# A change to a kernel

A Trainium2 kernel in raw Bass. Each change is traced through the code before it is run; then its result is given, and at the end why.

## The inputs

From the reference program:

~~~python
D_MODEL = 1024
BATCH = 1
SEQ = 512
DEPTH = 2
DEC_BATCH = 8
DEC_SEQ = 16
PAST_LEN = 512
CHUNK = 64
MIX_WIDTH = D_MODEL
RET_HEADS = 4
RET_HEAD_DIM = 64
RET_WIDTH = RET_HEADS * RET_HEAD_DIM
FOX_HEADS = 8
FOX_HEAD_DIM = 64
FOX_WIDTH = FOX_HEADS * FOX_HEAD_DIM
CONV_DIM = MIX_WIDTH - RET_WIDTH - FOX_WIDTH
CONV_W = 3
FFN_CONV_W = 3
D_FF = 256 * ((8 * D_MODEL // 3 + 255) // 256)
FOX_QBLOCK = 128
ROPE_BASE = 10000.0
NORM_EPS = 1e-6
PROJ_SIZES = (RET_WIDTH,) * 4 + (FOX_WIDTH,) * 3 + (FOX_HEADS,) + (CONV_DIM,) * 3
PROJ_DIM = sum(PROJ_SIZES)
kernel_name = "hybrid_streaming_retention_fox_conv"
_drawn_inputs = setup_inputs
def setup_inputs(seed: int = 0) -> dict:
    key = jax.random.key(seed)
    ks = jax.random.split(key, 24)
    f32 = jnp.float32
    nrm = lambda k, shape, sc: jax.random.normal(k, shape, f32) * sc
    return {
        "x_prompt": nrm(ks[0], (BATCH, SEQ, D_MODEL), 1.0),
        "x_sample": nrm(ks[1], (DEC_BATCH, DEC_SEQ, D_MODEL), 1.0),
        "cache_fox_k": nrm(ks[2], (DEPTH, DEC_BATCH, PAST_LEN, FOX_HEADS, FOX_HEAD_DIM), 1.0),
        "cache_fox_v": nrm(ks[3], (DEPTH, DEC_BATCH, PAST_LEN, FOX_HEADS, FOX_HEAD_DIM), 1.0),
        "cache_fox_logf": jax.nn.log_sigmoid(jax.random.uniform(ks[4], (DEPTH, DEC_BATCH, PAST_LEN, FOX_HEADS), f32, 1.0, 6.0)),
        "state_ret": nrm(ks[5], (DEPTH, DEC_BATCH, RET_HEADS, RET_HEAD_DIM, RET_HEAD_DIM), 0.3),
        "state_conv": nrm(ks[6], (DEPTH, DEC_BATCH, CONV_W - 1, CONV_DIM), 1.0),
        "state_ffn_conv": nrm(ks[7], (DEPTH, DEC_BATCH, FFN_CONV_W - 1, D_FF), 1.0),
        "norm_mix": 1.0 + nrm(ks[8], (DEPTH, D_MODEL), 0.02),
        "w_in": nrm(ks[9], (DEPTH, D_MODEL, PROJ_DIM), D_MODEL ** -0.5),
        "ret_gn_gain": 1.0 + nrm(ks[10], (DEPTH, RET_WIDTH), 0.02),
        "fox_q_gain": 1.0 + nrm(ks[11], (DEPTH, FOX_HEADS, FOX_HEAD_DIM), 0.02),
        "fox_k_gain": 1.0 + nrm(ks[12], (DEPTH, FOX_HEADS, FOX_HEAD_DIM), 0.02),
        "fox_f_bias": jax.random.uniform(ks[13], (DEPTH, FOX_HEADS), f32, 1.0, 6.0),
        "conv_w": nrm(ks[14], (DEPTH, CONV_W, CONV_DIM), CONV_W ** -0.5),
        "w_out": nrm(ks[15], (DEPTH, MIX_WIDTH, D_MODEL), MIX_WIDTH ** -0.5),
        "norm_ffn": 1.0 + nrm(ks[16], (DEPTH, D_MODEL), 0.02),
        "w_gate": nrm(ks[17], (DEPTH, D_MODEL, D_FF), D_MODEL ** -0.5),
        "w_up": nrm(ks[18], (DEPTH, D_MODEL, D_FF), D_MODEL ** -0.5),
        "ffn_conv_w": nrm(ks[19], (DEPTH, FFN_CONV_W, D_FF), FFN_CONV_W ** -0.5),
        "w_down": nrm(ks[20], (DEPTH, D_FF, D_MODEL), D_FF ** -0.5),
    }
def setup_inputs(seed=0):
    import zlib
    import numpy as np
    out = dict(_drawn_inputs(seed))
    spreads = {}
    factors = {'ret_gn_gain': 6.532, 'fox_q_gain': 8.0, 'fox_k_gain': 2.873}
    for name, (base, spread) in spreads.items():
        noise = np.random.default_rng([zlib.crc32(name.encode()), seed]).standard_normal(out[name].shape)
        drawn = base * np.exp(spread * noise) if base else spread * noise
        out[name] = __import__('jax').numpy.asarray(drawn.astype(out[name].dtype))
    for name, factor in factors.items():
        out[name] = (out[name] * factor).astype(out[name].dtype)
    return out
~~~

## The kernel

This version passes the check below. Parts that the changes do not touch are left out, as marked.

~~~python
from contextlib import ExitStack
import numpy as np
import concourse.bass as bass
from concourse import mybir
F32 = mybir.dt.float32
F32R = mybir.dt.float32r
BF16 = mybir.dt.bfloat16
ACT = mybir.ActivationFunctionType
ALU = mybir.AluOpType
X = mybir.AxisListType.X
P = 128
D = 1024
KT = D // P
SEQ, NB, NS, PAST = 512, 8, 16, 512
NTOK = SEQ + NB * NS
# ... lines 16 to 19 left out
RH, HD, FH = 4, 64, 8
# ... lines 21 to 27 left out
HALF = NTOK // 2
PADDED = 2 + SEQ + NB * (NS + 2)
# ... lines 30 to 47 left out
for _name, _n in (("ident", P), ("tri", 896), ("cs", TT * 64), ("kdec", TT * RH), ("qdec", 2 * P), ("g16", 2),
                  ("tris", P), ("bmask", NB), ("seen", NS), ("fsum", FH)):
# ... lines 50 to 52 left out
def tables():
# ... lines 54 to 59 left out
    put("ident", np.eye(P))
    pos = np.stack([t * P + p for t in range(TP)] + [PAST + p % NS], 1)
# ... lines 62 to 64 left out
    left = np.stack([SEQ - 1 - (t * P + p) for t in range(TP)] + [NS - 1 - p % NS], 1)
    put("kdec", gamma[None, None, :] ** left[:, :, None] * HD ** -0.5)
    par = p // HD
    put("qdec", np.stack([gamma[2 * hp + par][:, None] ** (p[None, :] % NS + 1) for hp in range(2)], 1))
    put("g16", np.stack([gamma[2 * hp + par] ** NS for hp in range(2)], 1))
    put("tri", (np.arange(896)[None, :] - 384) >= p[:, None])
    same = (p[:, None] // NS) == (p[None, :] // NS)
    put("tris", same & (p[:, None] <= p[None, :]))
    b8 = np.arange(NB)
    put("bmask", (p // NS)[:, None] == b8[None, :])
    put("seen", np.where(np.arange(NS)[None, :] <= p[:, None] % NS, 0.0, NEG))
# ... lines 76 to 87 left out
class Banks:
# ... lines 89 to 107 left out
    def count(self, key, l, it):
        bank, before, per = self.jobs[key]
        v = l * self.n[bank] + (before + 1)
        return v if per is None else v + it * per[bank]
    def bank(self, key):
        return self.jobs[key][0]
    def wait_room(self, eng, key, l, it=None):
        eng.wait_ge(self.free[self.bank(key)], self.count(key, l, it))
    def wait_full_before(self, eng, key, l, it=None):
        eng.wait_ge(self.full[self.bank(key)], self.count(key, l, it) - 1)
    def wait_full(self, eng, key, l, it=None):
        eng.wait_ge(self.full[self.bank(key)], self.count(key, l, it))
    def wait_taken(self, eng, key, l, it=None):
# ... lines 121 to 153 left out
WINO_OUT = {"a1": (0, 0), "b1": (0, 0), "c1": (1, 1), "a3": (1, 1), "a2": (0, 1), "c2": (0, 1), "a4": (1, 0)}
# ... lines 155 to 257 left out
def token_pieces(half):
    return [(0, HALF, 0)] if half == 0 else [(0, SEQ - HALF, HALF), (SEQ - HALF, HALF, None)]
def build(nc, a):
    with ExitStack() as ctx:
        sems = {}
        def sem(name):
            sems[name] = ctx.enter_context(nc.semaphore(name))
            return sems[name]
# ... lines 266 to 291 left out
        def K(name):
            o, n = CONST[name]
            return const[:, o:o + n]
# ... lines 295 to 305 left out
        bnew = own("bnew", [P, NB, NS])
# ... lines 307 to 314 left out
        (fqg, fkg, gng, t2f, qbd, ncp, _, hs0, ncl) = region(
# ... lines 316 to 318 left out
            [("by_qbd", [P, 2, P], F32), ("hs0", [P, PAST], F32R), ("ncl", [P, PAST], F32R)])
        (gains, os_, nch) = region(
            [("gains", [P, D], F32)],
            [("os", [P, 4, P], F32), ("nch", [P, PAST], F32R)])
# ... lines 323 to 365 left out
        heads = (hs0, hs1)
# ... lines 367 to 381 left out
            src = gains[:, :] if kind == "u" and j == 1 else raw[:, s, :]
            return src.rearrange("p (k f c) -> p f k c", k=4, f=2)[:, f]
        SS, VAR, RS = 0, 8, 16
        FSS, FVAR, FRS = (32, 176), (80, 224), (128, 272)
        GS, GM, GQ, GV, GR = 320, 340, 360, 380, 400
        NM, RSUM, REC = 420, 452, 484
        SB = 516
        def col(c, n=1, rows_=P):
            return small[0:rows_, c:c + n]
        ident_in = sem("ident_in")
        consts_in = sem("consts_in")
        masks_in = sem("masks_in")
        x_in = [sem(f"x_in{t}") for t in range(TT)]
        y_stored = sem("y_stored")
        pool_const = sem("pool_const")
        raw_in = [sem(f"raw_in{i}") for i in range(SLOTS)]
        up1_in = sem("up1_in")
        hi_split = sem("hi_split")
        lo_split = sem("lo_split")
        slab_used = sem("slab_used")
        taps_in = sem("taps_in")
        gains_in = sem("gains_in")
        gains_spread = sem("gains_spread")
        gains_second = sem("gains_second")
        xn_half = sem("xn_half")
        foxg_in = sem("foxg_in")
        lc_in = sem("lc_in")
        dec_in = sem("dec_in")
        s0_in = sem("s0_in")
        k_in = [sem(f"k_in{i}") for i in range(5)]
        v_in = [sem(f"v_in{i}") for i in range(4)]
        x_done = sem("x_done")
        sumsq = sem("sumsq")
        rstd = sem("rstd")
        xn_ready = sem("xn_ready")
        h_hi = sem("h_hi")
        fl_z = sem("fl_z")
        fl_e = sem("fl_e")
        lf_ready = sem("lf_ready")
        lcd_ready = sem("lcd_ready")
        ncc_ready = sem("ncc_ready")
        nc_ready = sem("nc_ready")
# ... lines 424 to 429 stand in the diff
        sexp = sem("sexp")
        lexp_ready = sem("lexp_ready")
        vm_used = sem("vm_used")
        rot_ready = sem("rot_ready")
        kw_ready = sem("kw_ready")
        silu_ready = sem("silu_ready")
        gs_ready = sem("gs_ready")
        qw_ready = sem("qw_ready")
        vm_ready = sem("vm_ready")
        s_new = sem("s_new")
        gn_d = sem("gn_d")
        gn_sq = sem("gn_sq")
        gn_v = sem("gn_v")
        gn_r = sem("gn_r")
        oret = sem("oret")
        fsq = sem("fsq")
        fss = sem("fss")
        frs = sem("frs")
        fn_ready = sem("fn_ready")
        k_stored = [sem(f"k_stored{i}") for i in range(2)]
        stores = sem("stores")
        hist_u = sem("hist_u")
        u_ready = sem("u_ready")
        cat_hi = sem("cat_hi")
        h_full = sem("h_full")
        cat_lo = sem("cat_lo")
        pnorm = sem("pnorm")
        q_ready = sem("q_ready")
        smax = sem("smax")
        u_last = sem("u_last")
        gpad_hist = sem("gpad_hist")
        gconv = sem("gconv")
        gsilu = sem("gsilu")
        gu_hi = sem("gu_hi")
        gu_ready = sem("gu_ready")
        glast = sem("glast")
        t_sum = sem("t_sum")
        t_hi = sem("t_hi")
        t_lo = sem("t_lo")
        s_sum = sem("s_sum")
        gu_done = sem("gu_done")
        gu_first = sem("gu_first")
# ... lines 472 to 499 left out
        def wait_k_stored(eng, t, l):
            half = t % 2
            eng.wait_ge(k_stored[half], l * (16 * ((TT + 1 - half) // 2)) + 16 * (t // 2 + 1))
# ... lines 503 to 541 left out
        def _(sp):
# ... lines 543 to 546 left out
            def load(n, l, src, at_event=None):
                if at_event is None:
# ... lines 549 to 572 left out
            def down_src(l, it, c):
                v = a["w_down"][bass.ds(l, 1), bass.ds(it * 256, 256) if it is not None else
                                slice((PAIRS - 1) * 256, DFF), :]
# ... lines 576 to 584 left out
            def first_loads(l, layer):
                if l > 0 or layer > 0:
                    sp.dma_start(gains[:, :], a["norm_mix"][bass.ds(layer, 1)].to_broadcast([P, D])).then_inc(gains_in, 16)
# ... lines 588 to 596 left out
            for l in range(DEPTH):
                def one(name):
                    return a[name][bass.ds(l, 1)]
                sp.dma_start(fbias[:, :], one("fox_f_bias").to_broadcast([P, FH])).then_inc(foxg_in, 16)
# ... lines 601 to 603 left out
                sp.dma_start(fqg[:, :], one("fox_q_gain").rearrange("o h d -> o (h d)").to_broadcast([P, FW])).then_inc(foxg_in, 16)
                sp.dma_start(fkg[:, :], one("fox_k_gain").rearrange("o h d -> o (h d)").to_broadcast([P, FW])).then_inc(foxg_in, 16)
                sp.dma_start(gng[:, :], one("ret_gn_gain").to_broadcast([P, RW])).then_inc(foxg_in, 16)
# ... lines 607 to 616 left out
                for n in range(6, 14):
                    load(n, l, slab_src(n, l))
                B.wait_taken(sp, "rst", l)
                for hp in range(2):
                    sp.dma_start(a["p_ret"][bass.ds(l, 1)].rearrange("o b h d e -> (o b h d) e")
                                 [P * hp:P * hp + P, :], pst[:, hp, :]).then_inc(stores, 16)
                sp.wait_ge(s_new, l + 1)
                for hp in range(2):
                    for par in range(2):
                        sp.dma_start(a["s_ret"][bass.ds(l, 1)].rearrange("o b h d e -> h d (o b) e")[2 * hp + par],
                                     s0[64 * par:64 * par + 64, hp, :].rearrange("d (b e) -> d b e", b=NB))\
                            .then_inc(stores, 16)
                for n in range(14, 18):
                    load(n, l, slab_src(n, l))
                sp.wait_ge(oret, l + 1)
                for blk in range(4):
                    sp.dma_start(lc[:, blk, :].rearrange("p (b h) -> p b h", b=NB),
                                 one("cache_fox_logf").rearrange("o b (k p) h -> k p (o b) h", p=P)[blk])\
                        .then_inc(lc_in, 16)
                for n in range(18, 23):
                    load(n, l, slab_src(n, l))
                sp.wait_ge(lf_ready, l + 1)
                sp.dma_start(a["p_fox_logf"][bass.ds(l, 1)].rearrange("o b (t p) h -> p (o b t) h", p=P),
                             lf[:, 0:TP, :]).then_inc(stores, 16)
                sp.dma_start(a["s_fox_logf"][bass.ds(l, 1)].rearrange("o b s h -> (o b s) h"),
                             lf[:, TS, :]).then_inc(stores, 16)
                for t in range(TT):
                    sp.wait_ge(fn_ready, l * (2 * TT) + TT + t + 1)
                    if t < TP:
                        dst = a["p_fox_k"][bass.ds(l, 1)].rearrange("o b s h d -> (o b s) (h d)")[t * P:(t + 1) * P, :]
                    else:
                        dst = a["s_fox_k"][bass.ds(l, 1)].rearrange("o b s h d -> (o b s) (h d)")
                    sp.dma_start(dst, n2[:, t % 2, :]).then_inc(k_stored[t % 2], 16)
                for n in range(23, 27):
                    load(n, l, slab_src(n, l))
                B.wait_taken(sp, ("c", 4, TT - 1), l)
                sp.dma_start(a["p_fox_v"][bass.ds(l, 1)].rearrange("o b (t p) h d -> p (o b t) (h d)", p=P),
                             fv[:, 0:TP, :]).then_inc(stores, 16)
                sp.dma_start(a["s_fox_v"][bass.ds(l, 1)].rearrange("o b s h d -> (o b s) (h d)"),
                             fv[:, TS, :]).then_inc(stores, 16)
                load(27, l, slab_src(27, l))
                B.wait_taken(sp, "cs", l)
# ... lines 659 to 664 stand in the diff
                                 bass.AP(scr_p.tensor, (l * FH + 2 * hp) * SEQ, [[0, P], [SEQ, 2], [1, SEQ]]))\
                        .then_inc(bcr_in[hp % 2], 16)
                sp.wait_ge(nc_out, l * 32 + 32)
                load_bcr(0)
                load_bcr(1)
                for h in range(FH):
                    sp.dma_start(bnew[NS * h:NS * h + NS, :, :],
                                 bass.AP(scr_n.tensor, (l * NB * FH + h) * P, [[0, NS], [FH * P + NS, NB], [1, NS]]))\
                        .then_inc(bnew_in, 16)
                for n in range(29, 31):
                    load(n, l, slab_src(n, l))
                B.wait_taken(sp, ("fs", 2, 1), l)
                load_bcr(2)
                B.wait_full(sp, "rsoT", l)
                sp.wait_ge(stores, l * (16 * STORES) + 16 * 10)
                load_k(l, 0)
                load_v(l, 0)
                B.wait_full(sp, ("cb_", 1, 1), l)
                load_k(l, 1)
                load_v(l, 1)
                sp.wait_ge(u_last, l + 1)
                B.wait_taken(sp, ("fs", 5, 1), l)
                load_bcr(3)
                load_k(l, 2)
                sp.wait_ge(cat_lo, l * CATS + 1)
                load_k(l, 3)
                load_v(l, 2)
                B.wait_taken(sp, ("fs", len(fox_units()) - 1, 1), l)
                load_v(l, 3)
                B.wait_full(sp, ("fo", 3), l)
                load_k(l, 4)
                B.wait_full(sp, ("ss", 0), l)
                load_k(l, 5)
                B.wait_full(sp, ("so", 0), l)
                load_v(l, 4)
                B.wait_full(sp, ("ss", 3), l)
                load_k(l, 6)
                B.wait_full(sp, ("so", 2), l)
                load_v(l, 5)
                B.wait_full(sp, ("ss", 4), l)
                load_k(l, 7)
                B.wait_full(sp, ("so", 3), l)
# ... lines 707 to 712 left out
                sp.dma_start(gains[:, :], one("norm_ffn").to_broadcast([P, D])).then_inc(gains_in, 16)
# ... lines 714 to 751 left out
                for k_, (p_, s_), c0, c1 in ((0, ("p_conv", "s_conv"), 0, CW), (1, ("p_ffn", "s_ffn"), CW, CW + DFF)):
                    sp.dma_start(a[p_][bass.ds(l, 1)].rearrange("o b w c -> (o b w) c"), lrows[0:2, c0:c1]).then_inc(stores, 16)
                    sp.dma_start(a[s_][bass.ds(l, 1)].rearrange("o b w c -> (o b w) c"), lrows[2:18, c0:c1]).then_inc(stores, 16)
# ... lines 755 to 768 left out
        def _(pool):
# ... lines 770 to 786 left out
            for l in range(DEPTH):
# ... lines 788 to 792 left out
                for t in range(TT):
                    pool.wait_ge(rot_ready, l * TT + t + 1)
                    pool.tensor_tensor(kw[:, t, :].rearrange("p (h d) -> p h d", h=RH),
                                       n2[:, t % 2, 256:512].rearrange("p (h d) -> p h d", h=RH),
                                       K("kdec").rearrange("p (t h) -> p t h", t=TT)[:, t, :].unsqueeze(2).to_broadcast([P, RH, HD]),
# ... lines 798 to 803 left out
                apart(pool)
                rsqrt(GV, GQ, GR, TT * RH, 1.0 / HD, gn_r)
                for t in range(TT):
                    pool.wait_ge(fss, l * (2 * TT) + t + 1)
                    apart(pool)
                    rsqrt(FSS[0] + 8 * t, FVAR[0] + 8 * t, FRS[0] + 8 * t, FH, 1.0 / HD, frs)
                pool.wait_ge(lc_in, l * 64 + 64)
                apart(pool)
                pool.tensor_copy(lcd[:, :, :], lc[:, :, :])
                pool.drain()
                pool.tensor_tensor(lcdl[:, :, :], lc[:, :, :], lcd[:, :, :].bitcast(F32), ALU.subtract)
                pool.drain().then_inc(lcd_ready, 1)
                for t in range(TT):
                    pool.wait_ge(fss, l * (2 * TT) + TT + t + 1)
                    apart(pool)
                    rsqrt(FSS[1] + 8 * t, FVAR[1] + 8 * t, FRS[1] + 8 * t, FH, 1.0 / HD, frs)
                pool.wait_ge(nc_ready, l + 1)
                pool.wait_ge(taps_in, 16 * (l + 1))
                apart(pool)
                pool.memset(upad[:, :, 0:2], 0.0)
                for ft in range(2):
                    pool.tensor_copy(upad[:, ft, 2 + SEQ:].rearrange("p (b s) -> p b s", b=NB)[:, :, 0:2],
                                     taps[:, ft, 0:16].rearrange("p (b w) -> p b w", b=NB))
                pool.drain().then_inc(hist_u, 1)
                pool.wait_ge(u_ready, l + 1)
                apart(pool)
                for ft in range(2):
                    pool.tensor_copy(last[:, ft, 0:2], upad[:, ft, SEQ:SEQ + 2])
                    pool.tensor_copy(last[:, ft, 2:18].rearrange("p (b w) -> p b w", b=NB),
                                     upad[:, ft, 2 + SEQ:].rearrange("p (b s) -> p b s", b=NB)[:, :, NS:NS + 2])
                pool.drain().then_inc(u_last, 1)
                def queries(b, u):
                    for par in range(2):
                        dst = qbd[64 * par:64 * par + 64, u, :].rearrange("p (c s) -> p c s", c=4)[:, :, 16 * par:16 * par + 16]
                        src = fqT[64 * par:64 * par + 64, :, SEQ + NS * b:SEQ + NS * b + NS]
                        pool.tensor_copy(dst, src)
                    pool.drain().then_inc(q_ready, 1)
                pool.wait_ge(fn_ready, l * (2 * TT) + 2 * TT)
                B.wait_taken(pool, ("qT", TT - 1), l)
                apart(pool)
                pool.wait_ge(nc_out, l * 32 + 32)
                pool.memset(qbd[:, :, :], 0.0)
# ... lines 846 to 853 stand in the diff
                pool.drain().then_inc(bnew_ready, 1)
                B.wait_taken(pool, ("fs", len(fox_units()) - 1, 1), l)
                apart(pool)
                for b in range(NB):
                    if b >= 2:
                        B.wait_full(pool, ("ss", b - 2), l)
                        apart(pool)
                    queries(b, b % 2)
                norm(1, l)
                pool.wait_ge(cat_lo, l * CATS + CATS)
                apart(pool)
                pool.memset(gpad[:, :, 0:2], 0.0)
                def ffn_pads(c):
                    for f in range(2):
                        tp = taps[:, bass.ds(c + f, 1), :] if not isinstance(c, int) else taps[:, c + f:c + f + 1, :]
                        pool.tensor_copy(gpad[:, f, 2 + SEQ:].rearrange("p (b s) -> p b s", b=NB)[:, :, 0:2],
                                         tp[:, 0, 0:16].rearrange("p (b w) -> p b w", b=NB))
                        pool.tensor_copy(ftap[:, f:f + 1, :], tp[:, :, 16:19])
                    pool.drain().then_inc(gpad_hist, 1)
                def ffn_last(c):
                    for f in range(2):
                        lp = last[:, bass.ds(c + f, 1), :] if not isinstance(c, int) else last[:, c + f:c + f + 1, :]
                        pool.tensor_copy(lp[:, 0, 0:2], gpad[:, f, SEQ:SEQ + 2])
                        pool.tensor_copy(lp[:, 0, 2:18].rearrange("p (b w) -> p b w", b=NB),
                                         gpad[:, f, 2 + SEQ:].rearrange("p (b s) -> p b s", b=NB)[:, :, NS:NS + 2])
                    pool.drain().then_inc(glast, 1)
                def weight_sums(kind, it, before):
                    other = "u" if kind == "g" else "g"
                    for j in range(2):
                        wait_loaded_loop(pool, (0 if kind == "g" else 4) + j, l, it)
                        apart(pool)
                    for name, out, x_, y_, op in (("S1", s1, quarter(kind, "A21"), quarter(kind, "A22"), ALU.add),
                                                  ("S2", s2, by_k(s1[:, :]), quarter(kind, "A11"), ALU.subtract),
                                                  ("S3", s3, quarter(kind, "A11"), quarter(kind, "A21"), ALU.subtract),
                                                  ("S4", s4, quarter(kind, "A12"), by_k(s2[:, :]), ALU.subtract)):
                        if before is not None:
                            wait_lo(pool, wino_event(other, dict(WINO_SUMS)[name]), l, before)
                            apart(pool)
                        pool.tensor_tensor(by_k(out[:, :]), x_, y_, op).then_inc(s_sum, 1)
                        if name in ("S1", "S3"):
                            pool.drain()
# ... lines 895 to 913 left out
        def _(act):
# ... lines 915 to 955 left out
            def norm(which, l, splits):
# ... lines 957 to 962 left out
                def second_half(t):
                    c0 = max(HALF - t * P, 0)
                    for g, out in enumerate((h12, h22)):
                        B.wait_taken(act, ("hT", which, t, g), l)
                        ins = act.activation(out[:, :, t * P + c0 - HALF:(t + 1) * P - HALF],
                                             bank[B.bank(("hT", which, t, g))][:, :].rearrange("p (k n) -> p k n", k=4)[:, :, c0:],
# ... lines 969 to 993 left out
            for l in range(DEPTH):
                split_to[0] = 0
                def evac(key, out, l, it=None, view=None):
                    B.wait_full(act, key, l, it)
                    src = bank[B.bank(key)][:, :] if view is None else view(bank[B.bank(key)])
# ... lines 999 to 1006 left out
                for half in range(2):
                    evac(("fl", half), flr[:, half * HALF:(half + 1) * HALF], l, view=lambda b: b[0:2 * FH, 0:HALF])
# ... lines 1009 to 1058 left out
                act.activation(nch[0:64, :].rearrange("r (k p) -> r k p", k=4),
# ... lines 1060 to 1062 left out
                act.wait_ge(nc_ready, l + 1)
                for i in range(4):
                    ft, half = i // 2, i % 2
                    evac(("cc_", ft, half), ccs[:, ft, half * HALF:(half + 1) * HALF], l, view=lambda b: b[:, 0:HALF])
# ... lines 1067 to 1105 left out
                def exps(n):
# ... lines 1107 to 1111 left out
                    c0 = PAST + NS * n
                    act.activation(ps[:, n % 2, c0:c0 + NS], ps[:, n % 2, c0:c0 + NS], ACT.Exp, scale=-1.0, bias=col(o + 2),
# ... lines 1114 to 1127 left out
                def gate(*parts):
                    for ft, half in parts:
                        key = ("g", "pro", ft, half)
                        B.wait_full(act, key, l)
                        for c0, c1, t0 in token_pieces(half):
                            src = bank[B.bank(key)][:, c0:c1]
                            if t0 is None:
                                ins = act.activation(gpad[:, ft, 2 + SEQ:].rearrange("p (b s) -> p b s", b=NB)[:, :, 2:],
                                                     src.rearrange("p (b s) -> p b s", b=NB), ACT.Copy)
                            else:
                                ins = act.activation(gpad[:, ft, 2 + t0:2 + t0 + c1 - c0], src, ACT.Copy)
# ... lines 1139 to 1171 left out
                def copied(kind, name, it):
                    key = (kind, "loop", name)
                    ft, half = WINO_OUT[name]
                    B.wait_full(act, key, l, it)
                    for c0, c1, t0 in token_pieces(half):
                        src = bank[B.bank(key)][:, c0:c1]
                        if t0 is None:
# ... lines 1179 to 1181 left out
                        else:
                            out = gpad[:, ft, 2 + t0:2 + t0 + c1 - c0] if kind == "g" else gu[:, ft, t0:t0 + c1 - c0]
# ... lines 1184 to 1244 left out
        def _(dve):
# ... lines 1246 to 1305 left out
            def heads(ap, n=FH):
# ... lines 1307 to 1319 left out
            for l in range(DEPTH):
# ... lines 1321 to 1330 left out
                if l == 0:
                    dve.tensor_copy(tri[:, :], K("tri"))
                cs = K("cs").rearrange("p (t s d) -> p t s d", t=TT, s=2)
                for t in range(TT):
# ... lines 1335 to 1341 left out
                    cos = cs[:, t, 0, :].unsqueeze(1)
                    sin = cs[:, t, 1, :].unsqueeze(1)
                    dve.tensor_tensor(ta.rearrange("p (h d) -> p h d", h=16), bk[:, :].rearrange("p (h d) -> p h d", h=16),
                                      cos.to_broadcast([P, 16, 32]), ALU.mult)
                    dve.tensor_tensor(tb[:, :, 0, :], xh[:, :, 1, :], sin.to_broadcast([P, 8, 32]), ALU.mult)
                    dve.tensor_tensor(tb[:, :, 1, :], xh[:, :, 0, :], sin.to_broadcast([P, 8, 32]),
# ... lines 1348 to 1363 left out
                dve.tensor_tensor(lf[:, :, :], bank[B.bank("flT")][:, 0:40].rearrange("p (t h) -> p t h", t=TT),
                                  fbias[:, :].unsqueeze(1).to_broadcast([P, TT, FH]), ALU.add).then_inc(B.free[B.bank("flT")], 1)
                def masked_values(h):
# ... lines 1367 to 1370 left out
                    dve.tensor_tensor(vm[:, h % 2, :].rearrange("p (b e) -> p b e", b=NB),
                                      rv[:, TS, h * HD:(h + 1) * HD].unsqueeze(1).to_broadcast([P, NB, HD]),
                                      K("bmask").unsqueeze(2).to_broadcast([P, NB, HD]),
                                      ALU.mult).then_inc(vm_ready, 1)
                B.wait_taken(dve, ("c", 1, TS), l)
                def products(hp):
                    for par in range(2):
                        key = ("rs", hp, par)
                        B.wait_full(dve, key, l)
                        dve.tensor_tensor(ptr[:, hp, par, :].rearrange("p (c n) -> p c n", c=TP),
                                          bank[B.bank(key)][:, :].rearrange("p (c n) -> p c n", c=TP),
                                          decp[:, 2 * hp + par, :].unsqueeze(1).to_broadcast([P, TP, P]),
# ... lines 1383 to 1399 left out
                dve.tensor_tensor(qw[:, :, :], rT[:, 0:2, SEQ:], K("qdec").rearrange("p (c n) -> p c n", c=2),
# ... lines 1401 to 1411 left out
                for hp in range(2):
                    key = f"rds{hp}"
                    dve.scalar_tensor_tensor(out=s0[:, hp, :], in0=s0[:, hp, :], scalar=K("g16")[:, hp:hp + 1],
# ... lines 1415 to 1429 left out
                for hp in range(2):
                    key = ("ro", hp)
                    dve.tensor_tensor(gnd[:, 0:16, :].rearrange("p (t h r) d -> p t h r d", t=TP, h=2)[:, :, hp],
                                      bank[B.bank(key)][:, :].rearrange("p (t r d) -> p t r d", t=TP, r=2),
                                      by_pair(col(GM, 16), hp).unsqueeze(3).to_broadcast([P, TP, 2, HD]),
                                      ALU.subtract).then_inc(B.free[B.bank(key)], 1)
                dve.tensor_tensor(gnd[:, 16:20, :], bank[B.bank("rsoT")][:, 0:4 * HD].rearrange("p (g d) -> p g d", g=4),
                                  col(GM + 16, 4).unsqueeze(2).to_broadcast([P, 4, HD]),
# ... lines 1438 to 1444 left out
                dve.tensor_tensor(gnsq[:, :, :], gnd[:, :, :], col(GR, 20).unsqueeze(2).to_broadcast([P, 20, HD]), ALU.mult)
# ... lines 1446 to 1449 left out
                for c in (2, 3):
# ... lines 1451 to 1454 left out
                    for t in range(TT + 1):
                        if t < TT:
                            dve.wait_ge(fsq, l * (2 * TT) + i * TT + t + 1)
                            dve.tensor_reduce(col(FSS[i] + 8 * t, 8), heads(tA[:, t % 2, :]), X, ALU.add).then_inc(fss, 1)
                        if t > 0:
# ... lines 1460 to 1463 left out
                            dve.tensor_tensor(heads(n1[:, :]), heads(bank[B.bank(key)][:, :]),
                                              col(FRS[i] + 8 * s_, 8).unsqueeze(2).to_broadcast([P, FH, HD]),
# ... lines 1466 to 1481 left out
                    if c == 2:
# ... lines 1483 to 1510 left out
                        dve.tensor_tensor(lexp[:, :].rearrange("p (b h) -> p b h", h=FH),
                                          lf[:, TS, :].unsqueeze(1).to_broadcast([P, NB, FH]),
                                          K("bmask").unsqueeze(2).to_broadcast([P, NB, FH]), ALU.mult).then_inc(lexp_ready, 1)
# ... lines 1514 to 1516 left out
                dve.scalar_tensor_tensor(out=ncl[0:64, :].rearrange("r (k p) -> r k p", k=4),
                                         in0=bank[B.bank("cc")][0:64, :].rearrange("r (p k) -> r k p", k=4), scalar=-1.0,
                                         in1=nch[0:64, :].rearrange("r (k p) -> r k p", k=4).bitcast(F32),
# ... lines 1520 to 1525 left out
                dve.drain().then_inc(nc_ready, 1)
# ... lines 1527 to 1529 left out
                def mul_bank(out_of, key, other):
                    ft, half = key[-2:]
                    for c0, c1, t0 in token_pieces(half):
                        src = bank[B.bank(key)][:, c0:c1]
                        t1 = None if t0 is None else t0 + c1 - c0
                        ins = dve.tensor_tensor(out_of(ft, t0, t1), by_batch(src) if t0 is None else src, other(ft, t0, t1),
                                                ALU.mult)
                    return ins
                def plain(buf):
                    return lambda ft, t0, t1: by_batch(buf[:, ft, SEQ:]) if t0 is None else buf[:, ft, t0:t1]
                def in_padded(buf):
                    return lambda ft, t0, t1: (by_batch(buf[:, ft, 2 + SEQ:])[:, :, 2:] if t0 is None
                                               else buf[:, ft, 2 + t0:2 + t1])
                def conv_out(buf):
                    return lambda ft, t0, t1: (by_batch(buf[:, ft, NY - NB * (NS + 2):NY])[:, :, 2:] if t0 is None
# ... lines 1545 to 1589 left out
                def conv_times(ft, half):
                    key = ("cb_", ft, half)
# ... lines 1592 to 1628 left out
                def maxima(n):
# ... lines 1630 to 1637 left out
                    c0 = PAST + NS * n
                    dve.tensor_tensor_reduce(out=ps[:, n % 2, c0:c0 + NS], in0=bank[B.bank(("sn", n))][:, 0:NS], in1=bnew[:, n, :],
# ... lines 1640 to 1646 left out
                def turned_rows(n):
# ... lines 1648 to 1650 left out
                    if n <= NB:
                        dve.memset(ps[:, (n - 1) % 2, PAST + NS * (n - 1):PAST + NS * n], 0.0)
                        ins = dve.tensor_copy(pTs[:, (n - 1) % 2, 512:640], bk[:, 0:P])
                    if n >= 2:
                        for par in range(2):
                            src = bk[64 * par:64 * par + 64, P:2 * P].rearrange("p (c s) -> p c s", c=4)
                            ins = dve.tensor_copy(os_[64 * par:64 * par + 64, :, NS * (n - 2):NS * (n - 1)],
# ... lines 1658 to 1748 left out
                def added(kind, name, it):
                    key = (kind, "loop", name)
                    ft, half = WINO_OUT[name]
                    out_of = in_padded(gpad) if kind == "g" else plain(gu)
                    B.wait_full(dve, key, l, it)
                    for c0, c1, t0 in token_pieces(half):
                        src = bank[B.bank(key)][:, c0:c1]
                        t1 = None if t0 is None else t0 + c1 - c0
                        out = out_of(ft, t0, t1)
                        ins = dve.tensor_tensor(out, out, by_batch(src) if t0 is None else src, ALU.add)
# ... lines 1759 to 1870 left out
        def _(pe):
            ident = K("ident")
            identb = maskb[:, 0:P]
            def mm(out, lhsT, rhs, start, stop):
                return pe.matmul(out, lhsT=lhsT, rhs=rhs, start=start, stop=stop, skip_group_check=True)
            def mm3(out, lh, ll, rh, rl, start, stop):
                mm(out, lh, rh, start, False)
                mm(out, lh, rl, False, False)
                return mm(out, ll, rh, False, stop)
# ... lines 1880 to 1886 left out
            def tm_slab(n, i, last_, acts, nk, kbase, keys, l, tiles=range(TT)):
# ... lines 1888 to 1890 left out
                for t in tiles:
# ... lines 1892 to 1894 left out
                    for k in range(nk):
                        ts = slice(t * P, t * P + P)
# ... lines 1897 to 1902 left out
            def fm_job(n0, keys, l, parts=(0, 1)):
                for i in parts:
                    ready(n0 + i, l)
                    s_ = slot(n0 + i)
                    for key in keys:
                        ft, half = key[-2:]
# ... lines 1909 to 1911 left out
                        for k in range(4):
                            ws = slice(256 * k + P * ft, 256 * k + P * ft + P)
                            ts = slice(half * HALF, half * HALF + HALF)
# ... lines 1915 to 1920 left out
            def transposes(key, parts, l, it=None):
# ... lines 1922 to 1924 left out
                for dst, src in parts:
                    ins = pe.transpose(dst, src, ident[0:src.shape[0], 0:src.shape[0]])
# ... lines 1927 to 1952 left out
            def chunk(c, l, name, ready_):
                for i, t0, t1, t in CHUNK_PARTS:
                    tm_slab(C0 + 4 * c + i, i, i == 3, (hhi, hlo), 2, 2 * i, [("c", c, t_) for t_ in range(TT)], l,
                            tiles=range(t0, t1))
                    if t is not None:
# ... lines 1958 to 1961 left out
            for c in range(2):
                mm(bank[6 + c][:, :], ob[0:1, 0, :], vb[0:1, 0, c, :], True, True).then_inc(gains_spread, 1)
            pe.wait_ge(ident_in, 16)
            for l in range(DEPTH):
# ... lines 1966 to 1990 left out
                for half in range(2):
                    key = ("fl", half)
                    B.wait_room(pe, key, l)
                    ts = slice(half * HALF, half * HALF + HALF)
                    for k in range(KT):
                        for h_ in (hhi, hlo):
                            ins = mm(bank[B.bank(key)][0:2 * FH, 0:HALF], wfl[:, k, :, :].rearrange("p s n -> p (s n)"),
                                     h_[:, k, ts], k == 0 and h_ is hhi, k == KT - 1 and h_ is hlo)
                        if half == 1 and k == 3:
# ... lines 2000 to 2002 left out
                for half in range(2):
                    B.wait_taken(pe, ("fl", half), l)
# ... lines 2005 to 2013 left out
                for t in range(TT):
                    ins = mm(bank[B.bank("flT")][:, t * FH:(t + 1) * FH], flr[:, t * P:(t + 1) * P], K("fsum")[0:2 * FH, :], True, True)
                fill(ins, "flT")
                B.wait_all_taken(pe, [("rt", t) for t in range(TT)] + [("c", 1, t) for t in range(TT)], l)
                def scores(hp):
                    for par in range(2):
                        B.wait_room(pe, ("rs", hp, par), l)
                    for c in range(TP):
                        ts = slice(c * P, (c + 1) * P)
                        for par in range(2):
                            r0 = 64 * par
                            key = ("rs", hp, par)
                            ins = mm(bank[B.bank(key)][:, ts], rT[r0:r0 + 64, 2 + hp, ts], rT[r0:r0 + 64, hp, ts], True, True)
                            if c == TP - 1:
                                fill(ins, key)
                def retained(hp):
# ... lines 2030 to 2033 left out
                    for c in range(TP):
                        ts = slice(c * P, (c + 1) * P)
                        for par in range(2):
                            h = 2 * hp + par
                            ins = mm(bank[B.bank(key)][64 * par:64 * par + 64, ts], rv[:, c, h * HD:(h + 1) * HD],
                                     ptr[:, hp, par, ts], True, c == 0)
                        for par in range(2) if c > 0 else ():
                            r0 = 64 * par
                            ins = mm(bank[B.bank(key)][r0:r0 + 64, ts], st[r0:r0 + 64, c - 1, hp * HD:(hp + 1) * HD],
                                     decq[r0:r0 + 64, hp, (c - 1) * P:c * P], False, True)
# ... lines 2044 to 2047 left out
                for t in range(TP):
                    for hp in range(2):
                        for par in range(2):
                            c = slice((2 * hp + par) * HD, (2 * hp + par + 1) * HD)
                            o = (2 * t + hp) * HD
                            ins = mm(bank[B.bank("rst")][64 * par:64 * par + 64, o:o + HD], kw[:, t, c], rv[:, t, c], True, True)
# ... lines 2054 to 2070 left out
                for hp in range(2):
                    for par in range(2):
                        r0 = 64 * par
                        key = f"rss{par}"
                        ins = mm(bank[B.bank(key)][:, hp * P:(hp + 1) * P], rT[r0:r0 + 64, 2 + hp, SEQ:],
                                 rT[r0:r0 + 64, hp, SEQ:], True, True)
                        if hp == 1:
                            fill(ins, key)
                for h in range(RH):
                    r0 = 64 * (h % 2)
# ... lines 2081 to 2086 left out
                    ins = mm(bank[B.bank(key)][r0:r0 + 64, :], kw[:, TS, h * HD:(h + 1) * HD], vm[:, h % 2, :], True, True)
# ... lines 2088 to 2097 left out
                for hp in range(2):
                    for par in range(2):
                        h, r0 = 2 * hp + par, 64 * par
                        mm(out[r0:r0 + 64, hp * P:(hp + 1) * P], rv[:, TS, h * HD:(h + 1) * HD], ptr[:, 0, 0, h * P:(h + 1) * P],
                           hp == 0, False)
                for hp in range(2):
                    for b in range(NB):
                        c0 = hp * P + b * NS
                        for par in range(2):
                            r0 = 64 * par
                            ins = mm(out[r0:r0 + 64, c0:c0 + NS], s0[r0:r0 + 64, hp, b * HD:(b + 1) * HD],
                                     qw[r0:r0 + 64, hp, b * NS:(b + 1) * NS], False, b == NB - 1)
# ... lines 2110 to 2116 left out
                for i in (1, 2):
                    chunk2(i, [3, TS], l)
                chunk2(3, range(TT), l)
                chunk(3, l, "qT", lambda t: pe.wait_ge(fn_ready, l * (2 * TT) + t + 1))
                chunk(4, l, "kT", lambda t: pe.wait_ge(fn_ready, l * (2 * TT) + TT + t + 1))
                pe.wait_ge(lf_ready, l + 1)
                B.wait_room(pe, "cs", l)
                for i in range(TP):
                    for lf_ in (lfxh, lfxl):
                        ins = mm(bank[B.bank("cs")][0:FH, P * i:], lf_[:, i, :], tri[:, 384:896 - P * i],
                                 i == 0 and lf_ is lfxh, i == TP - 1 and lf_ is lfxl)
                fill(ins, "cs")
                pe.wait_ge(lcd_ready, l + 1)
                B.wait_room(pe, "cc", l)
                for i in range(TP):
                    for lc_ in (lcd, lcdl):
                        ins = mm(bank[B.bank("cc")][0:64, P * i:], lc_[:, i, :],
                                 tri[:, 384:896 - P * i], i == 0 and lc_ is lcd, i == TP - 1 and lc_ is lcdl)
                fill(ins, "cc")
                pe.wait_ge(lexp_ready, l + 1)
                B.wait_room(pe, "cn", l)
                fill(mm(bank[B.bank("cn")][0:64, 0:P], lexp[:, :], K("tris"), True, True), "cn")
                def gated(ft, half):
                    fm_job(CB, [("cb_", ft, half)], l)
                def tokens_turned(g):
                    pe.wait_ge(oret, l + 1)
                    bk = bank[B.bank(("orT", g))]
                    transposes(("orT", g), [(bk[:, r * 256 + (t % 2) * P:r * 256 + (t % 2) * P + P], gs[:, t, r * P:(r + 1) * P])
                                            for t in range(2 * g, min(2 * g + 2, TT)) for r in range(2)], l)
                for first, name in ((CC, "cc_"), (CH, "ch_")):
                    fm_job(first, [(name, i // 2, i % 2) for i in range(4)], l)
                pe.wait_ge(masks_in, 16)
                B.wait_all_taken(pe, [(name, t) for name in ("qT", "kT") for t in range(TT)]
                                 + [("c", 4, t) for t in range(TT)], l)
                def scores(n):
                    u = n % 2
                    pe.wait_ge(q_ready, l * NB + n + 1)
                    past, new = ("ss", n), ("sn", n)
                    bp, bn = bank[B.bank(past)], bank[B.bank(new)]
                    B.wait_room(pe, new, l)
                    for p_ in range(4):
# ... lines 2158 to 2168 stand in the diff
                        ins = mm(bp[r, :], qbd[:, u, r], kcache[K_HOME[n]][:, p_, :], False, True)
                    fill(ins, past)
                units = fox_units()
                NU = len(units)
                for n in range(NU + 3):
                    if n < NU:
                        hp, qbs = units[n]
                        out = [bank[B.bank(("fs", n, par))] for par in range(2)]
                        for par in range(2):
                            B.wait_room(pe, ("fs", n, par), l)
                        for i, (qb, o, N) in enumerate(fox_offsets(qbs)):
                            for par in range(2):
                                r = slice(64 * par, 64 * par + 64)
                                mm(out[par][:, o:o + N], fqT[r, hp, qb * P:(qb + 1) * P], fkT[r, hp, 0:N], i == 0, False)
                        for par in range(2):
                            for qb, o, N in fox_offsets(qbs):
                                ins = mm(out[par][:, o + N - P:o + N], identb, maskb[:, P:2 * P], False, True)
                            fill(ins, ("fs", n, par))
                        if n < 2:
                            gated(0, n)
                    if n == NU:
                        tokens_turned(0)
                        tokens_turned(1)
                    if n == NU + 1:
                        tokens_turned(2)
                    if n == NU + 2:
                        scores(0)
                    if 2 <= n < NU + 2:
                        m = n - 2
                        pe.wait_ge(pnorm, l * NU + m + 1)
                        nb = fox_banks_t(units[m][1])
                        for i in range(nb):
                            key = ("ft", m, i)
                            bk = bank[B.bank(key)]
                            blocks = [(i, k) for k in range(4)] if nb == 2 else [(par, k) for par in range(2) for k in range(2)]
                            transposes(key, [(bk[:, j * P:(j + 1) * P], pf[:, m % 3, par, k * P:(k + 1) * P])
                                             for j, (par, k) in enumerate(blocks)], l)
                    if n >= 3:
                        m = n - 3
                        hp, qbs = units[m]
                        key = ("fo", hp)
# ... lines 2210 to 2213 left out
                        for qb, o, N in fox_offsets(qbs):
                            for k in range(qb + 1):
                                for par in range(2):
                                    h = 2 * hp + par
                                    ins = mm(bank[B.bank(key)][64 * par:64 * par + 64, qb * P:(qb + 1) * P],
# ... lines 2219 to 2239 left out
                def values(n):
# ... lines 2241 to 2246 left out
                    for k in range(5):
                        for p_ in range(4):
                            c = slice(p_ * P, (p_ + 1) * P)
                            ins = mm(bank[B.bank(key)][32 * p_:32 * p_ + 32, 0:P],
# ... lines 2251 to 2284 left out
                def gate_part(i, half):
                    fm_job(G0, [("g", "pro", ft, half) for ft in range(2)], l, parts=(i,))
# ... lines 2287 to 2301 left out
                def products(kind, it):
                    for i, (name, _, tokens) in enumerate(WINO):
# ... lines 2304 to 2311 left out
                        for k in range(4):
                            ws = slice(P * k, P * k + P)
# ... lines 2314 to 2316 left out
                def down(it):
                    pe.wait_ge(gu_ready, it + (l * PAIRS + 1))
                    for c in range(2):
                        wait_lo(pe, 7 + c, l, it)
                        for t in range(TT):
                            key = ("d", "loop", c, t)
                            B.wait_room(pe, key, l, it)
                            ts = slice(t * P, t * P + P)
# ... lines 2325 to 2344 left out
OUTS = (("y_prompt", (1, SEQ, D)), ("y_sample", (NB, NS, D)),
        ("p_fox_k", (DEPTH, 1, SEQ, FH, HD)), ("p_fox_v", (DEPTH, 1, SEQ, FH, HD)), ("p_fox_logf", (DEPTH, 1, SEQ, FH)),
        ("p_ret", (DEPTH, 1, RH, HD, HD)), ("p_conv", (DEPTH, 1, 2, CW)), ("p_ffn", (DEPTH, 1, 2, DFF)),
        ("s_fox_k", (DEPTH, NB, NS, FH, HD)), ("s_fox_v", (DEPTH, NB, NS, FH, HD)), ("s_fox_logf", (DEPTH, NB, NS, FH)),
# ... lines 2349 to 2371 left out
~~~

## The check

Each version is built for the chip and then run in the instruction-level simulator with its race detector on. The run must end, and the outputs must be finite and agree with the reference within bounds. A version can fail by a data race, a semaphore race, a deadlock, NaN or inf, wrong values, a read of memory that it has not written, or a refusal by the build. The simulator fills memory that was never written with NaN and refuses most reads of bytes that still belong to an earlier tile.

## Change 1, to the kernel above

~~~diff
--- before.py
+++ after.py
@@ -424,6 +424,7 @@
         nc_out = sem("nc_out")
         bcr_in = [sem(f"bcr_in{i}") for i in range(2)]
         heads_ready = sem("heads_ready")
+        low_in = sem("low_in")
         bnew_in = sem("bnew_in")
         bnew_ready = sem("bnew_ready")
         pexp = sem("pexp")
@@ -659,6 +660,7 @@
                 sp.dma_start(scr_p[l], ncp[0:FH, :]).then_inc(nc_out, 16)
                 sp.wait_ge(nc_ready, l + 1)
                 sp.dma_start(scr_n[l], wcn[0:NB * FH, :]).then_inc(nc_out, 16)
+                sp.dma_start(nch[NB * FH:2 * NB * FH, :].bitcast(F32), ncl[0:NB * FH, :].bitcast(F32)).then_inc(low_in, 16)
                 load(28, l, slab_src(28, l))
                 def load_bcr(hp):
                     sp.dma_start(bcr[:, hp % 2, :, :],
@@ -846,8 +848,10 @@
                 B.wait_full(pool, "rsoT", l)
                 pool.wait_ge(stores, l * (16 * STORES) + 16 * 10)
                 for half in range(2):
-                    pool.tensor_copy(heads[half][0:NB * FH, :].rearrange("r (c s) -> r c s", s=NS),
-                                     K("ident")[0:NB * FH, 32 * half:32 * half + 32].unsqueeze(2).to_broadcast([NB * FH, 32, NS]))
+                    for r0 in (0, NB * FH):
+                        r, c0 = slice(r0, r0 + NB * FH), r0 + 32 * half
+                        pool.tensor_copy(heads[half][r, :].rearrange("r (c s) -> r c s", s=NS),
+                                         K("ident")[r, c0:c0 + 32].unsqueeze(2).to_broadcast([NB * FH, 32, NS]))
                 pool.drain().then_inc(heads_ready, 1)
                 pool.wait_ge(bnew_in, (l + 1) * (16 * FH))
                 pool.tensor_tensor(bnew[:, :, :], bnew[:, :, :], K("seen").unsqueeze(1).to_broadcast([P, NB, NS]), ALU.add)
@@ -2158,11 +2162,10 @@
                         r = slice(32 * p_, 32 * p_ + 32)
                         ins = mm(bn[r, 0:NS], qbd[:, u, r], fkT[:, p_, SEQ + NS * n:SEQ + NS * n + NS], True, True)
                     fill(ins, new)
-                    pe.wait_ge(nc_ready, l + 1)
+                    pe.wait_ge(low_in, 16 * (l + 1))
                     B.wait_room(pe, past, l)
                     pe.wait_ge(heads_ready, l + 1)
-                    for sums_ in (nch, ncl):
-                        mm(bp[:, :], heads[n // 4][0:NB * FH, P * (n % 4):P * (n % 4) + P], sums_[0:NB * FH, :], sums_ is nch, False)
+                    mm(bp[:, :], heads[n // 4][:, P * (n % 4):P * (n % 4) + P], nch[:, :], True, False)
                     wait_cached(pe, k_in, K_HOME, n, l)
                     for p_ in range(4):
                         r = slice(32 * p_, 32 * p_ + 32)
~~~

### Trace

1. The hunks in order.
- Hunk 1 adds the semaphore `low_in`.
- Hunk 2 adds an SP-queue DMA, SBUF to SBUF, from `ncl[0:64, :]` to `nch[64:128, :]`, both viewed as F32, with `low_in` += 16.
- Hunk 3 makes the Pool fill of `heads[half]` (`hs0`, `hs1`) cover rows 0:64 and 64:128, reading `K("ident")` at shifted columns.
- Hunk 4, in PE `scores(n)`, replaces the wait on `nc_ready` by `low_in >= 16*(l+1)`, and replaces two K=64 matmuls into `bp` by one K=128 matmul over `heads[..][:, ...]` and `nch[:, :]`.

2. Values. NB*FH = 64.
- For r0 = 0, c0 = 32*half, as before: `heads[half][r, (c s)] = ident[r, 32*half + c]`.
- For r0 = 64, half 0 reads columns 64:96 and half 1 reads 96:128, inside the 128 columns of `ident`. Row 64+j holds 1 where 64+j = 64 + 32*half + c, so j = 32*half + c. The lower rows repeat the upper selector.
- The matmul gives sum over j of sel[j]*nch[j] + sel[j]*nch[64+j]. With nch[64+j] = ncl[j], this is the old sum.
- n = 0 uses `hs0` columns 0:128, n = 3 columns 384:512, n = 7 `hs1` columns 384:512.
- `start=True` falls on the first write of the group, and the four later matmuls add with `False`. The arithmetic is unchanged.

3. Shapes. `("nch", [P, PAST], F32R)` and `("hs0", [P, PAST], F32R)` have 128 partitions, so rows 64:128 exist and nothing grows. The declaration of `hs1` is left out. lhsT is [128, 128], rhs is [128, 512], and the output is 512 fp32 columns, one bank. The Pool copies have input and output on the same partitions 64:128, and the two r0 copies write disjoint rows, so no core reads another core's fresh write.

4. Semaphore `low_in`. There is one DMA per layer. Layer 0 takes it 0 to 16 and PE waits for 16; layer 1 takes it 16 to 32 and PE waits for 32. Can the layer-1 DMA fill the count of layer 0? It is issued after `sp.wait_ge(nc_ready, 2)`. Before that, SP passes `B.wait_full(sp, ("ss", 4), l)` in layer 0, which PE fills only after its `low_in >= 16` wait. The two DMAs are never in flight together.

5. The removed wait `pe.wait_ge(nc_ready, l + 1)`. It ordered the PE reads of `nch[0:64]` and `ncl`. SP executes `sp.wait_ge(nc_ready, l + 1)` two lines above the new DMA, so `low_in` complete implies `nc_ready`. `ncl` is written by the DVE `scalar_tensor_tensor(out=ncl[0:64, :]...)` ahead of `dve.drain().then_inc(nc_ready, 1)`. That DVE instruction reads `nch[0:64]` as `in1`, so the ACT write is upstream of it; the wait between them is left out. No cycle forms: the DMA needs only `nc_ready`, which needs PE's `"cc"` job, issued before `scores`.

6. Is the DMA legal? Both sides are bitcast to F32, so source and destination dtypes agree. The Trainium skill, DMA: Bandwidth & Descriptors, restricts casts to the GpSimd queue and says a float32r destination always casts; the F32 view of the destination avoids that on SP. Partitions sit in dim 0 on both sides, with 2048 contiguous bytes per row. PE then reads those rows as F32R although they were written through an F32 view. The bytes come from an F32R tile. The Trainium skill does not say whether the build objects, so this stays a small open risk.

7. Does the new write of `nch[64:128]` collide with an alias? The region reads `[("gains", [P, D], F32)]` against `[("os", [P, 4, P], F32), ("nch", [P, PAST], F32R)]`. In bytes, `gains` is 0:4096, `os_` is 0:2048 and `nch` is 2048:4096.
- `os_` is disjoint from `nch`.
- In the mixing phase `gains` is read by the first norm, which precedes the projections that produce `lf`, `"cn"` and `nc_ready`. The ACT write `nch[0:64]` is older than `nc_ready` and takes the same byte range after the same whole-tile reads.
- The next writer is `sp.dma_start(gains[:, :], one("norm_ffn")...)`. SP has passed `("so", 3)` and `("ss", 4)` by then, which are after PE saw `low_in` complete, so write after write is ordered.
- The PE read of `nch` at n = 7 stays at the same place in `scores`. The wait that guards the `gains` load is left out (707 to 712); a fill of that bank covers all rows of the matmul.
- The FFN use `gains[:, :] if kind == "u" and j == 1` of layer 0 precedes layer 1's `norm_mix` load on SP, which precedes `nc_ready` = 2.

8. Does the new write of `heads[half][64:128]` collide? `hs0` shares its region with `fqg, fkg, gng, t2f, qbd, ncp`, placed after the `by_qbd` filler. The Pool passes these waits first: `fn_ready >= l*2*TT + 2*TT`, `("qT", TT-1)` taken, `nc_out >= l*32 + 32`, `"rsoT"` full, and `stores >= l*16*STORES + 160`.
- `fqg`, `fkg` appear to serve the q/k normalisation that ends at `fn_ready` = 10 for l = 0 (TT = 5); their reads and those of `t2f` are left out.
- `ncp[0:FH]` is read by the `scr_p` DMA, covered by `nc_out`.
- These waits are whole-phase counts, not row counts, so they hold for rows 64:128 as for 0:64.
- The `stores` count of 160 is ten DMAs: 2 `p_ret`, 4 `s_ret`, 2 logf, 2 v. It includes the `s0[64*par:...]` stores of both row halves.
- What `hs1` aliases is left out.
All four copies precede `pool.drain().then_inc(heads_ready, 1)`, and PE keeps `pe.wait_ge(heads_ready, l + 1)`.

9. The new read of `ncl` by DMA: who overwrites `ncl` next? PE no longer reads it, so the read must finish before reuse. `ncl` lies after `by_qbd` (1024 bytes) and `hs0` (2048 bytes), at offset 3072. The Pool's `memset(qbd...)` of 1024 bytes and the `hs0` copy lie below that, if `by_qbd` covers `qbd` as its name and size suggest; the first list is left out. The next writers printed are layer 1's `fkg`/`gng` loads and the DVE `ncl` write, all downstream of layer 0's `scores`, which follow `low_in` = 16.

10. Unwritten bytes. The matmul reads `nch[0:64]` (ACT), `nch[64:128]` (new DMA, all 512 columns) and `heads` rows 0:128, columns 0:512 (32 x 16 per copy). Each is written under its own name before `low_in` or `heads_ready`. No stale `gains` value reaches the product.

11. Weighing. The values, counts and waits hold on the printed lines, and no fault is certain. The riskiest new access is the DMA write into `nch[64:128]`, which aliases `gains`; it is closed by `sp.wait_ge(nc_ready, l + 1)` before it and `pe.wait_ge(low_in, 16 * (l + 1))` after it. Remaining possibilities are a build objection to F32-viewed writes feeding an F32R matmul, then an unseen alias under rows 64:128 of `hs1`. The forecast is a pass.

Verdict before the run: it passes the check (chance of passing: 80 in 100).

### Result

The version failed with a data race.

~~~text
RaceCondition: Serialization hazard (Pool instruction with Q7 core 4 writing SBUF partitions 64-79 then Pool instruction with Q7 core 0 writing SBUF partitions 64-79): the earlier instruction is Pool instruction #61 and engine Pool is only synchronized with Pool instructions through #60 when the current instruction issues; two Q7 cores both reading, or both writing, the same 16 SBUF partitions at the same time can corrupt data and hang the Pool engine (seen on trn2 hardware). Make the Pool engine wait for the earlier instruction's completion before it issues the current one.
Earlier instruction:
I-984 :  PL Memset wait:S[nc_out]>=32 out=[dt.float32@qbd_78_set:[[256, 128], [1, 256]]] mode=Const constant=0 
Current instruction:
I-988 :  PL TensorCopy out=[dt.float32r@hs0_81_set+32768:[[512, 64], [1, 512]]] in=[dt.float32@const_50_set+114112:[[1782, 64], [1, 32], [0, 16]]] 
~~~

## Trying a fix

The message pairs Pool instruction #61, I-984, `pool.memset(qbd[:, :, :], 0.0)` over 128 partitions, with I-988, the half 0 copy into `hs0`: offset 32768 = 64 * 512 is row 64. Cores are counted from each operand's start partition, so partitions 64-79 belong to core 4 in the memset and to core 0 in the copy. Pool is synchronized only through #60, and the waits between the two do not cover #61. The new loop value `r0 = NB * FH` set this off; the old copies started at partition 0. A repair can wait for the memset or keep the core assignment. Full-height instructions do the latter: `ident` columns 32*half onward are zero in rows 64:128, columns 64+32*half onward are zero in rows 0:64, so their sum is both selectors.

~~~diff
--- before.py
+++ after.py
@@ -849,8 +849,8 @@
                 pool.wait_ge(stores, l * (16 * STORES) + 16 * 10)
                 for half in range(2):
-                    for r0 in (0, NB * FH):
-                        r, c0 = slice(r0, r0 + NB * FH), r0 + 32 * half
-                        pool.tensor_copy(heads[half][r, :].rearrange("r (c s) -> r c s", s=NS),
-                                         K("ident")[r, c0:c0 + 32].unsqueeze(2).to_broadcast([NB * FH, 32, NS]))
+                    c0, c1 = 32 * half, NB * FH + 32 * half
+                    pool.tensor_tensor(heads[half][:, :].rearrange("r (c s) -> r c s", s=NS),
+                                       K("ident")[:, c0:c0 + 32].unsqueeze(2).to_broadcast([P, 32, NS]),
+                                       K("ident")[:, c1:c1 + 32].unsqueeze(2).to_broadcast([P, 32, NS]), ALU.add)
                 pool.drain().then_inc(heads_ready, 1)
                 pool.wait_ge(bnew_in, (l + 1) * (16 * FH))
~~~

Both fills now start at partition 0 and span 128, like the memset, so each Q7 core keeps its own 16 partitions and no wait is needed. Every sum is 0+0, 1+0 or 0+1, exact in the F32R output, and no semaphore count or space changes. The remaining risks are a left-out alias under the upper rows of `hs1`, or a fault in the new DMA path that the Pool hazard hid. Both look smaller than the chance of a pass. Chance of passing: 85 in 100.

The patched version passed the check.

The run confirms that the full-height additions remove the reported hazard and keep the values within bounds; the patched version was not run on a chip. The patch cures the fault by keeping the memset's core assignment, adds no ordering, and gives up no part of the change. One correction: "columns 32*half onward are zero in rows 64:128" holds for the 32 columns read, since columns 64:128 carry ones in those rows.

## Why change 1 failed

The rule comes from the message: two Q7 cores may not both write, or both read, the same 16 partitions at once. The Trainium skill, GPSIMD Engine Reference, warns that consecutive Pool instructions are no barrier between cores. Before the change the copies began at partition 0, like the memset, so each partition kept its core. The message reports corruption and hangs on trn2; the chip case is not run.

The trace in hindsight. Step 3 went wrong in its scope: "the two r0 copies write disjoint rows, so no core reads another core's fresh write". It compared the copies only with each other, and only for read after write. It never set them against their Pool neighbour, `pool.memset(qbd[:, :, :], 0.0)`, in the printed code above them.

Step 8's "they hold for rows 64:128 as for 0:64" concerns other engines' work and says nothing of Pool's own order. Step 9 met the memset but tested byte ranges only.

The printed code gave a hint: Pool phases are repeatedly separated by `pool.drain()`, and the new copy changes the start partition without one.

Step 11's choice of the DMA write into `nch[64:128]` as the riskiest new access was therefore wrong, and so was its claim that the waits hold on the printed lines: those between the memset and the copies do not wait for the memset. The F32-view objection of step 6 did not arise, since the patched version keeps that DMA and passes. The values in step 2 and the semaphore counts in step 4 hold.

To carry over. When a change adds a GpSimd instruction whose start partition differs from that of an earlier Pool instruction covering the same partitions, check for a drain or completion wait between the two, even where they write different tensors or both only read. Waits on other engines' semaphores do not by themselves order Pool's own cores. Where the values allow it, one instruction with the earlier start partition avoids the question.
